# A change to a kernel

A Trainium2 kernel in Tile. Each change is traced through the code before it is run; then its result is given, and at the end why.

## The inputs

From the reference program:

~~~python
D_MODEL = 1024
BATCH = 1
SEQ = 256
DEPTH = 2
GRID_W = 64
CTX_LEN = 256
EPS = 1e-6
ROPE_BASE = 10000.0
ATTN_BLOCK = 128
A_HEADS = 4
A_DK = 128
A_DV = 128
A_WIDTH = A_HEADS * A_DK
HGRN_CHUNK = 16
B_HEADS = 4
B_HALF = 64
B_DV = 2 * B_HALF
B_WIDTH = B_HEADS * B_DV
EVEN_IN = 5 * A_WIDTH + 3 * B_WIDTH
C_HEADS = 16
C_KV_HEADS = 4
C_HEAD_DIM = 64
C_WINDOW = 128
ODD_IN = (C_HEADS + 2 * C_KV_HEADS) * C_HEAD_DIM
N_EXPERTS = 16
N_GROUPS = 4
EXPERTS_PER_GROUP = N_EXPERTS // N_GROUPS
TOP_K = 2
D_EXPERT = 1024
MOE_BLOCK = 128
N_EVEN = (DEPTH + 1) // 2
N_ODD = DEPTH // 2
F32 = jnp.float32
DEPTH_2 = 1
D_MIX = D_MODEL
ATTN_HEADS = 4
QK_NOPE_DIM = 128
QK_ROPE_DIM = 64
QK_HEAD_DIM = QK_NOPE_DIM + QK_ROPE_DIM
V_HEAD_DIM = 128
ATTN_WIDTH = ATTN_HEADS * V_HEAD_DIM
Q_LORA_RANK = 256
KV_LORA_RANK = 128
ROPE_THETA = 10000.0
Q_BLOCK = 128
LRU_WIDTH = D_MIX - ATTN_WIDTH
LRU_HEADS = 4
LRU_BLOCK = LRU_WIDTH // LRU_HEADS
CONV_WIDTH = 4
LRU_C = 8.0
D_FF_EXPERT = 256
def setup_inputs(seed=0):
    out = dict(first_inputs(seed))
    for name, value in second_inputs(seed + 1).items():
        if name != "x":
            out[name + "_2"] = value
    return out
def setup_inputs(seed=0):
    import zlib
    import numpy as np
    out = dict(_drawn_inputs(seed))
    spreads = {}
    factors = {'norm_mix_g': 2.769,
     'hgrn_lb_logits': 8.0,
     'hgrn_onorm_g': 4.229,
     'diff_subln_g': 3.317,
     'swa_sink': 64.0,
     'norm1_g_2': 3.122,
     'q_a_norm_2': 7.214,
     'kv_a_norm_2': 3.458,
     'q_norm_2': 8.0,
     'k_norm_2': 8.0,
     'lru_ba_2': 27.114,
     'lru_bx_2': 8.0,
     'attn_out_norm_2': 14.962,
     'lru_out_norm_2': 15.319,
     'b_router_group_2': 18.319,
     'b_router_expert_2': 27.913,
     'conv_b_2': 2.985,
     'norm2_g_2': 5.454}
    for name, (base, spread) in spreads.items():
        noise = np.random.default_rng([zlib.crc32(name.encode()), seed]).standard_normal(out[name].shape)
        drawn = base * np.exp(spread * noise) if base else spread * noise
        out[name] = __import__('jax').numpy.asarray(drawn.astype(out[name].dtype))
    for name, factor in factors.items():
        out[name] = (out[name] * factor).astype(out[name].dtype)
    return out
~~~

## The kernel

This version passes the check below. Parts that the changes do not touch are left out, as marked.

~~~python
import itertools
from contextlib import ExitStack
import numpy as np
import concourse.bass as bass
from concourse import mybir
from concourse.ap import AP
F32 = mybir.dt.float32
F32R = mybir.dt.float32r
BF16 = mybir.dt.bfloat16
I32 = mybir.dt.int32
U8 = mybir.dt.uint8
AF = mybir.ActivationFunctionType
ALU = mybir.AluOpType
AX = mybir.AxisListType
PSUM = bass.MemoryType.PSUM
DRAM = bass.MemoryType.DRAM
P = 128
D = 1024
KT = 8
# ... lines 20 to 30 left out
NVEC = 119, 176
NVR = 3
C_ID, C_TRI, C_SEL, C_GW, C_EW, C_TOK, C_E0 = 0, 128, 256, 258, 262, 294, 296
C_RK, C_LOW4, C_LOW8, C_ROW = 328, 344, 360, 424
NCST = 440
D_IOTA, D_SWA, D_CAUS, D_INV = 0, 512, 1024, 1152
D_HM, D_ROPE = 1184, 2208
NCS2 = 2848
PLAN = (96, 64, 96, 32) + (96, 64, 96, 64) + (96, 96, 64, 96) + (96, 64, 96, 64)
PLAN2 = (64,) * 12 + (32,) * 20
FIXED2 = 6
AHEAD = 4
# ... lines 43 to 48 stand in the diff
    p = np.arange(P)
    c[:, C_ID:C_ID + P] = np.eye(P)
    r = D_ROPE
    for m in range(P):
        b, q = divmod(m, 32)
        if q < 16:
            e[b * 32 + q + 16, r + m] = -1.0
        else:
            e[b * 32 + q - 16, r + m] = 1.0
    t = np.arange(256)
    half = 32
    inv = (1.0 / (np.float32(10000.0) ** (np.arange(0, half, 2, dtype=np.float32) / np.float32(half)))).astype(np.float32)
# ... lines 61 to 84 left out
    for rank, i in enumerate(place):
# ... lines 86 to 113 left out
class Columns:
    def __init__(self, x):
        self.t = [t.rearrange("p a d -> p (a d)").rearrange("p (k n) -> p k n", k=KT // 2) for t in x.t]
        self.shape = [P, KT, 512]
# ... lines 118 to 123 left out
class K:
    caps = (PLAN, 64, PLAN2)
    def __init__(self, tc, ins, out):
        self.tc, self.nc, self.I, self.out = tc, tc.nc, ins, out
        self.n = 0
        self.ac = {}
        self.nw2, self.nw4 = 10, 7
# ... lines 131 to 133 left out
    def t(self, pool, shape, tag, dt=F32, **kw):
        self.n += 1
        return pool.tile(list(shape), dt, name=f"{tag}_{self.n}", tag=tag, **kw)
    def pool(self, st, **kw):
        return st.enter_context(self.tc.tile_pool(**kw))
    def w2(self, pool, shape, dt=F32):
        return self.t(self.B or pool, shape, "w2", dt, bufs=self.nw2)
    def w4(self, pool, shape, dt=F32):
        return self.t(pool, shape, "w4", dt, bufs=self.nw4)
    def page(self, src, q=None):
        n = src.shape[2]
        m = 8 if n <= 256 else 4
        ws = []
        for i in range(0, KT, m):
            w = self.t(self.pg, [P, m, n], "pg")
            (q or self.nc.sync).dma_start(out=w, in_=src[:, i:i + m, :])
            ws.append(w)
        return Halves(ws)
    def setup(self, ctx, pages):
        tc, nc, I = self.tc, self.nc, self.I
        self.const = self.pool(ctx, name="const", bufs=1)
        self.pg = self.pool(ctx, name="pg", bufs=pages)
# ... lines 156 to 160 left out
        self.late = self.pool(ctx, name="late", bufs=1, reuse_waits="tile")
        self.xs = Tokens([self.const.tile([P, 2, D], F32, name="xs"), self.t(self.late, [P, 2, D], "pg")])
# ... lines 163 to 169 left out
    def vectors(self, ps, vr):
        nc = self.nc
        nc.scalar.dma_start(out=vr, in_=self.I["vecs"].rearrange("(a p) n -> p a n", a=NVR))
        tp = self.t(ps, [P, NVR, P], "tp")
# ... lines 174 to 179 left out
        self.st = self.const.tile([P, 2, KT, 32], F32, name="st")
        nc.vector.memset(self.st, 0.0)
        for i, (s, j) in enumerate(((0, 0), (0, 1), (1, 0))):
            nc.vector.tensor_tensor(out=self.st[:, s, :, j], in0=self.vc[:, i * 8:(i + 1) * 8],
                                    in1=sg[:, i * 8:(i + 1) * 8], op=ALU.mult)
    def ada_chunk(self, ps, which, j, parts):
        nc, I = self.nc, self.I
        w = I["ada_w"][which] if which < 2 else I["w_ada_2"]
        s = 0 if which < 2 else 1
        wt = self.page(w[j])
        pa = self.t(ps, [P, 512], "ad", bufs=1) if which == 2 and j >= 4 else self.t(ps, [P, 512], "mm")
        for kk in range(2):
            for g in range(4):
                k = g + 4 * kk
                nc.tensor.matmul(out=pa[32 * g:32 * g + 32, :], lhsT=self.st[:, s, k, :],
                                 rhs=wt[:, k, :], start=(kk == 0), stop=(kk == 1))
# ... lines 196 to 221 left out
    def as_row(self, ps, tag, which, v, who, row):
        nc = self.nc
        for half in range(2):
            pr = self.t(ps, [P, 512], tag)
# ... lines 226 to 243 left out
    def h_transposed(self, ps, pool, hT, tiles, acol, bcol, src=None):
# ... lines 245 to 275 left out
    def split(self, pool, w, tag, bufs, copy=None):
        nc = self.nc
        tags = [tag] * 2 if isinstance(tag, str) else tag
        bufs = [bufs] * 2 if isinstance(bufs, int) else bufs
# ... lines 280 to 331 left out
        tp = self.t(ps, [P, 4, P], "tp")
# ... lines 333 to 340 left out
    def hgrn_head(self, ps, A, hT, w, h, vt, yT):
# ... lines 342 to 366 left out
        nc.scalar.copy(out=Pm, in_=pd)
# ... lines 368 to 386 left out
        pg = self.proj_feat(ps, hT, w, 3 * P, 0, 512)
# ... lines 388 to 409 left out
        po = self.t(ps, [P, 4, P], "o", bufs=2)
# ... lines 411 to 421 left out
    def rope_t(self, ps, A, src, out):
        nc = self.nc
        pr = self.t(ps, [P, 256], "lv")
# ... lines 425 to 429 left out
    def diff_lambda(self):
# ... lines 431 to 433 left out
        pr = self.t(sm, [P, 2, 64], "dlp", bufs=1)
# ... lines 435 to 443 left out
    def diff_head(self, ps, A, hT, w, c0, h, vt, yT):
# ... lines 445 to 456 left out
        po = self.t(ps, [P, 4, P], "o", bufs=2)
        for ti in range(4):
            k0, nk = (0, 512) if ti < 2 else (256, 256)
            nt = nk // P
            pr, rc = [], []
            for m in range(2):
                sc = self.t(ps, [P, nk], "lv")
# ... lines 464 to 489 left out
    def out_proj(self, ps, A, yT, w, tiles, rows, layer, tmp=None, x0=None):
# ... lines 491 to 505 left out
    def end_B(self, st, n, name, h=True):
# ... lines 507 to 513 left out
        return self.pool(st, name=f"Y{name}", bufs=1, side="right", reuse_waits="tile")
# ... lines 515 to 522 left out
        nc, I = self.nc, self.I
# ... lines 524 to 554 left out
    def router(self, ps, A, layer, t):
        nc = self.nc
        x, w = self.xs[:, t, :], t // 2
        xT = self.w4(A, [P, KT, P])
        junk = self.w4(A, [P, D])
        ss = self.t(self.sm, [P, 1], "ss")
        nc.scalar.activation(out=junk, in_=x, func=AF.Square, accum_out=ss)
        nc.vector.tensor_scalar(out=ss, in0=ss, scalar1=1.0 / D, scalar2=EPS, op0=ALU.mult, op1=ALU.add)
        r = self.t(self.sm, [P, 1], f"rr{t}", bufs=1)
        nc.gpsimd.tensor_tensor(out=r, in0=ss, in1=self.nh[:, 0:1], op=ALU.pow)
        if self.h:
            hi, lo = (y[:, t, :] for y in self.h)
            nc.scalar.activation(out=hi, in_=x, func=AF.Copy, scale=r)
            nc.vector.scalar_tensor_tensor(out=lo, in0=x, scalar=r, in1=hi.bitcast(F32), op0=ALU.mult, op1=ALU.subtract)
        self.rr.append(r)
        for k4 in range(2):
# ... lines 571 to 574 left out
            (nc.vector.tensor_copy if k4 else nc.scalar.copy)(out=xT[:, k4 * 4:k4 * 4 + 4, :], in_=tp)
        nl = self.rb.shape[2]
        pl = self.t(ps, [P, nl], "lv")
# ... lines 578 to 580 left out
    def mixer0(self):
        tc, nc, I = self.tc, self.nc, self.I
        with ExitStack() as st:
            A = self.pool(st, name="A", bufs=2, reuse_waits="tile")
            parts = self.pool(st, name="parts", bufs=3, reuse_waits="tile")
            ps = self.pool(st, name="psA", bufs=2, space=PSUM, reuse_waits="tile")
            self.vectors(ps, self.w2(A, [P, NVR, P]))
            x0 = []
            for i in range(4):
                x = self.w4(A, [P, D])
# ... lines 591 to 598 left out
            def weights(src):
                return self.split(A, self.page(src), "wh", 3)
            vt, dv = (self.t(A, [P, 4, 512], n, bufs=1) for n in ("vt", "dv"))
            w = weights(I["w0a"][0])
            self.hm = self.t(A, [P, 8, P], "hm", U8, bufs=1)
            hm = self.w4(A, [P, 1024])
# ... lines 605 to 608 left out
            for t in range(4):
                nc.scalar.copy(out=vt[:, t, :], in_=self.proj_tok(ps, hT, t, w, 0, 512))
            yT = Columns(self.xs)
            hg, df = {}, {}
            def dval(_=0):
                w = weights(I["w0a"][1])
                for t in range(4):
                    nc.scalar.copy(out=dv[:, t, :], in_=self.proj_tok(ps, hT, t, w, 0, 512))
            def H(h):
                if h not in hg:
                    hg[h] = self.hgrn_head(ps, A, hT, weights(I["w0b"][h]), h, vt, yT)
                next(hg[h])
            def F(h):
                if h not in df:
                    df[h] = self.diff_head(ps, A, hT, weights(I["w0c"][h]), 0, h, dv, yT)
# ... lines 624 to 632 left out
            g1 = [self.as_row(ps, "lv", 0, 2, who, self.w4(A, [P, D])) for who in range(2)]
            x0 = []
            for i in range(4):
                x = self.w4(A, [P, D])
# ... lines 637 to 643 left out
    def mixer1(self):
        tc, nc, I = self.tc, self.nc, self.I
        with ExitStack() as st:
            self.nw4 = 5
            A = self.pool(st, name="A1", bufs=2, reuse_waits="tile")
            parts = self.pool(st, name="parts1", bufs=3, reuse_waits="tile")
            ps = self.pool(st, name="psA1", bufs=2, space=PSUM, reuse_waits="tile")
# ... lines 651 to 664 left out
            for b in range(2):
                pm = self.proj_feat(ps, hT, w, b * P, 0, 512)
                raw = self.w2(A, [P, 256])
                nc.scalar.copy(out=raw, in_=pm[:, 0:256])
                t = self.t(B, [P, 512], "kT")
                nc.scalar.copy(out=t[:, 256:512], in_=pm[:, 256:512])
# ... lines 671 to 673 left out
            for t in range(4):
                nc.scalar.copy(out=v[:, t, :], in_=self.proj_tok(ps, hT, t, w, 256, 256))
            yT = self.t(A, [P, KT, 256], "yT1", bufs=1)
            todo = [(w_, (v_, h_)) for w_, v_ in ((1, 4), (1, 3), (1, 5), (2, 1), (2, 0)) for h_ in range(2)]
            for b in range(8):
# ... lines 679 to 682 left out
                nc.scalar.copy(out=raw, in_=pm)
# ... lines 684 to 686 left out
                for _ in range((1, 1, 1, 1, 1, 1, 1, 1)[b]):
                    w_, v_ = todo.pop(0)
                    self.ada(ps, parts, w_, (v_,))
            for w_, v_ in todo:
                self.ada(ps, parts, w_, (v_,))
            Y = self.end_B(st, PA1, "1")
            self.ffn_gain(1)
            self.router_start(ps, A, 1)
            g1 = [self.as_row(ps, "lv", 1, 2, 0, self.w4(A, [P, D]))]
            wo = []
            for half in range(2):
                w = self.page(I["w1o"][half])
                wo.append(self.split(A, w, "wh", 4))
            self.out_proj(ps, A, self.split_y(Y, yT, ("y0", "y1")), wo, range(2), g1, 1, lambda: self.t(parts, [P, 512], "part"))
    def swa_block(self, ps, A, q, k, v, b, sink, nsink, swa, yT):
        nc = self.nc
        heads = [(b // 4) * 8 + (b % 4) + 4 * m for m in range(2)]
# ... lines 704 to 714 stand in the diff
                nc.vector.reduce_max(out=mx, in_=sc, axis=AX.X)
                self.ts(nb[:, m, t:t + 1], mx, -0.125, ALU.mult, nsink[:, h:h + 1], ALU.min)
                p_ = self.w2(A, [P, 512])
                nc.scalar.activation(out=p_, in_=sc, func=AF.Exp, scale=0.125, bias=nb[:, m, t:t + 1], accum_out=sm[:, m, t:t + 1])
                pr.append(p_)
        es = self.t(self.sm, [P, 2, 2], "es4")
        for m in range(2):
            nc.scalar.activation(out=es[:, m, :], in_=nb[:, m, :], func=AF.Exp, bias=sink[:, heads[m]:heads[m] + 1])
# ... lines 723 to 733 stand in the diff
                    nc.scalar.activation(out=x, in_=x, func=AF.Copy, scale=sm[:, m, t:t + 1])
# ... lines 735 to 743 stand in the diff
        nc, I, A = self.nc, self.I, self.sm
        pi_ = self.t(A, [P, 2], "pos_i", I32, bufs=1)
        nc.sync.dma_start(out=pi_, in_=I["positions_2"].rearrange("o (t p) -> p (o t)", p=P), allow_slow_non_contiguous=True)
        pf = self.t(A, [P, 2], "pos_f", bufs=1)
        nc.vector.tensor_copy(pf, pi_)
        inv = tmp[:, 0:32]
        nc.sync.dma_start(out=inv, in_=I["cst2"][:, D_INV:D_INV + 32])
        ang, k = (tmp[:, i:i + 64].rearrange("p (t n) -> p t n", t=2) for i in (32, 96))
        self.tt(ang, inv.unsqueeze(1).to_broadcast([P, 2, 32]), pf.unsqueeze(2).to_broadcast([P, 2, 32]), ALU.mult)
        magic = 12582912.0
        def parts_of(m):
            c, rest = [], m
            for _ in range(2):
                f, e = np.frexp(rest)
                hi = float(np.ldexp(np.round(f * 4096.0), int(e) - 12))
                c.append(hi)
                rest -= hi
            return c + [float(np.float32(rest))]
        def less(x, m, shift):
            self.ts(k, x, float(1.0 / m), ALU.mult, shift, ALU.add)
# ... lines 764 to 770 left out
        for i, (shift, add) in enumerate(((0.25, np.pi / 2), (0.0, 0.0))):
# ... lines 772 to 774 left out
            if add:
                self.ts(x, x, float(add), ALU.add)
# ... lines 777 to 793 left out
    def rope_tok(self, A, x, c, s, out):
        n = x.shape[1]
# ... lines 796 to 803 left out
    def mixer2(self):
        tc, nc, I = self.tc, self.nc, self.I
        self.nw2, self.nw4 = 5, 3
        with ExitStack() as st:
            A = self.pool(st, name="A2", bufs=2, reuse_waits="tile")
            ps = self.pool(st, name="psA2", bufs=2, space=PSUM, reuse_waits="tile")
            B = self.begin_B("B2")
            row = self.t(self.pg, [P, D], "pg")
# ... lines 812 to 814 left out
            wkvb = self.t(B, [P, D], "wkvb", bufs=1)
            nc.sync.dma_start(out=row, in_=I["final_norm_g"].unsqueeze(0).broadcast_to([P, D]))
# ... lines 817 to 822 left out
            posb = self.t(B, [P, 256], "posb", I32, bufs=1)
# ... lines 824 to 829 left out
            xg = self.t(A, [P, 2, D], "mT", bufs=1)
            junk = self.t(A, [P, 2, D], "qkT", bufs=1)
            xn, rs = [], []
            for t in range(2):
                x = self.xs[:, t, :]
# ... lines 835 to 837 left out
                for i, src in enumerate((x, g)):
                    nc.scalar.activation(out=junk[:, t, :], in_=src, func=AF.Square, accum_out=ss[:, i:i + 1])
                ms = self.t(self.sm, [P, 2], "ms2f", bufs=2)
                self.ts(ms, ss, 1.0 / D, ALU.mult)
# ... lines 842 to 845 left out
                n = self.w4(A, [P, D])
# ... lines 847 to 850 left out
            for t in range(2):
                nc.scalar.activation(out=self.xs[:, t, :], in_=xg[:, t, :], func=AF.Copy, scale=rs[t][:, 0:1])
# ... lines 853 to 855 left out
            for t in range(2):
                nc.scalar.copy(out=lat[:, t, :], in_=self.proj_tok(ps, hT, t, w0, 0, 448))
# ... lines 858 to 865 left out
            todo = iter(ada[0:3] + [lru, None, None, *ada[3:4], lru, None, *ada[4:5], lru, *ada[5:], wo, wo])
            def fill(n=1):
                for f in itertools.islice(todo, n):
# ... lines 869 to 872 left out
            Y = self.end_B(st, PA2, "2", h=False)
            self.ffn_gain(2)
            self.router_start(ps, A, 2)
            g1 = [self.as_row(ps, "lv", 2, 2, 0, self.w4(A, [P, D]))]
            self.out_proj(ps, A, self.split_y(A, mT, ("qkT", "aux")), wos, range(2), g1, 2, lambda: self.t(Y, [P, 512], "t", bufs=2))
    def mla(self, ps, A, B, lat, wqb, wkvb, qn, kn, caus, mT, fill):
# ... lines 879 to 881 left out
        for t in range(2):
            for (c0, n, v) in ((0, 256, V_QA), (256, P, V_KVA)):
                x = lat[:, t, c0:c0 + n]
# ... lines 885 to 887 left out
                for b in range(n // P):
                    tp = self.t(ps, [P, P], "tp")
                    nc.tensor.transpose(tp, xn[:, b * P:(b + 1) * P], self.idn)
                    nc.scalar.activation(out=qaT[:, c0 // P + b, t * P:(t + 1) * P], in_=tp, func=AF.Copy,
                                         scale=self.vc[:, v + b:v + b + 1])
# ... lines 893 to 906 left out
        for t in range(2):
            ts_ = slice(t * P, (t + 1) * P)
            for w in range(2):
# ... lines 910 to 912 left out
                src, pes = [], None
# ... lines 914 to 957 left out
        scale = 192.0 ** -0.5
        for t in range(2):
# ... lines 960 to 963 left out
            po = self.t(ps, [P, 4, P], "o", bufs=1)
            s_ = self.t(self.sm, [P, 4], "s4", bufs=2)
            for h0 in range(2):
                sc = self.t(ps, [P, nh, nk], "lv")
# ... lines 968 to 986 left out
                pT = self.w2(A, [P, nh, t + 1, P])
# ... lines 988 to 1012 left out
    def lru(self, ps, A, B, hT, gl, wg, posb, mT):
# ... lines 1014 to 1026 left out
        for b0 in (0, 2):
# ... lines 1028 to 1061 left out
        for b0, xc, r, a2 in gates:
            nc.scalar.activation(out=a2, in_=a2, func=AF.Sqrt, scale=-1.0, bias=1.0)
        for b0, xc, r, a2 in gates:
# ... lines 1065 to 1080 left out
        pr = self.t(ps, [P, 2, P], "lv")
# ... lines 1082 to 1088 left out
    def tt(self, out, a, b, op):
        self.nc.vector.tensor_tensor(out=out, in0=a, in1=b, op=op)
    def ts(self, out, a, s1, op0, s2=None, op1=None):
        if s2 is None:
            self.nc.vector.tensor_scalar(out=out, in0=a, scalar1=s1, scalar2=None, op0=op0)
        else:
            self.nc.vector.tensor_scalar(out=out, in0=a, scalar1=s1, scalar2=s2, op0=op0, op1=op1)
    def first_max(self, R, c, weights, tag):
        nt, n = c.shape[1], c.shape[2]
# ... lines 1098 to 1119 left out
        nt, m = goh.shape[1], E // ng
# ... lines 1121 to 1127 left out
    def route_sigmoid(self, R, L, nt, normed):
# ... lines 1129 to 1135 left out
        pr = self.t(R, [P, nt * 4, 6], "prs")
# ... lines 1137 to 1142 left out
        goh, _ = self.first_max(R, gs, self.cst[:, C_GW:C_GW + 4], "goh")
        rk = self.ranks(R, sg, 4)
        oh = self.chosen(R, rk, goh, E, 4)
        def weights():
            wt = self.t(R, [P, 2, nt], "wt")
            tmp = self.t(R, [P, 2, nt, E], "tmp")
            self.tt(tmp, oh, aff.unsqueeze(1).to_broadcast([P, 2, nt, E]), ALU.mult)
            nc.vector.reduce_sum(out=wt, in_=tmp, axis=AX.X)
            s = self.t(R, [P, nt], "ws")
            self.tt(s, wt[:, 0, :], wt[:, 1, :], ALU.add)
            nc.vector.reciprocal(out=s, in_=s)
            self.tt(wt, wt, s.unsqueeze(1).to_broadcast([P, 2, nt]), ALU.mult)
            return wt
        return oh, weights
    def route_softmax(self, R, L, nt, normed):
# ... lines 1158 to 1164 left out
        def weights():
            gl = self.t(R, [P, nt, 4], "gl")
            self.tt(gl, L[:, :, 0:4], mg.unsqueeze(2).to_broadcast([P, nt, 4]), ALU.subtract)
            nc.scalar.activation(out=gl, in_=gl, func=AF.Exp)
            gp = self.t(R, [P, nt], "gp")
            nc.vector.reduce_sum(out=gp, in_=gl, axis=AX.X)
            tmp = self.t(R, [P, 2, nt, E], "tmp")
            self.tt(tmp, oh, el.unsqueeze(1).to_broadcast([P, 2, nt, E]), ALU.mult)
            m = self.t(R, [P, 2, nt], "em")
            nc.vector.reduce_sum(out=m, in_=tmp, axis=AX.X)
            e = self.t(R, [P, nt], "ee")
            self.tt(e, m[:, 1, :], m[:, 0, :], ALU.subtract)
            nc.scalar.activation(out=e, in_=e, func=AF.Exp)
            s = self.t(R, [P, nt], "ws")
            nc.vector.scalar_tensor_tensor(out=s, in0=e, scalar=1.0, in1=gp, op0=ALU.add, op1=ALU.mult)
            wt = self.t(R, [P, 2, nt], "wt")
            nc.vector.reciprocal(out=wt[:, 0, :], in_=s)
            self.tt(wt[:, 1, :], wt[:, 0, :], e, ALU.mult)
            return wt
# ... lines 1184 to 1187 left out
    def slots(self, ps, R, oh, nt, E, plan):
        nc = self.nc
        M = self.t(R, [P, nt, E], "M", BF16)
        self.tt(M, oh[:, 0], oh[:, 1], ALU.add)
        pr = self.t(ps, [P, nt + 1, E], "x")
# ... lines 1193 to 1202 left out
        base, cap = self.t(R, [P, E], "base"), self.t(R, [P, E], "cap")
# ... lines 1204 to 1249 left out
    def pick(self, R, oh, g, tag):
        _, _, nt, E = oh.shape
# ... lines 1252 to 1260 left out
        at = self.t(R, [E, E], "at")
# ... lines 1262 to 1270 left out
    def beyond(self, R, oh, info, nt, E, plan, ob):
        nc = self.nc
        rank, base, cap, _ = info
# ... lines 1274 to 1299 left out
    def gather(self, s, G, sl, base, n, xT):
        nc, nt, ps = self.nc, s.nt, s.ps
        a = self.ac[s.layer]
        oh = []
        for t in range(nt):
# ... lines 1305 to 1308 left out
            else:
                self.tt(b, sl[:, :, t], base.to_broadcast([P, 2]), ALU.subtract)
            m = self.t(G, [P, n], "oha")
# ... lines 1312 to 1314 left out
        if nt == 4:
# ... lines 1316 to 1318 left out
            kind = self.t(G, [P, n], "kind")
            nc.scalar.copy(out=kind, in_=pc)
        yield
        for k in range(KT):
            px = self.t(ps, [P, nt // 2, n], "x")
            for w in range(nt // 2):
                ops = [(x[:, t, k * P:(k + 1) * P], oh[t]) for t in (2 * w, 2 * w + 1) for x in s.h]
                for i, (l_, r_) in enumerate(ops):
                    nc.tensor.matmul(out=px[:, w, :], lhsT=l_, rhs=r_, start=(i == 0), stop=(i == len(ops) - 1))
            o = xT[:, k, 0:n]
            if nt == 4 or k % 2:
                nc.scalar.activation(out=o, in_=px[:, 0, :], func=AF.Identity, scale=a[:, 4, k, 0:1], bias=a[:, 3, k, 0:1])
# ... lines 1331 to 1336 left out
            yield
    def block(self, s, base):
        nc, M = self.nc, s.M
        sid = self.t(self.sm, [P, 1], "sid")
        if isinstance(base, int):
            self.ts(sid, self.cst[:, C_TOK:C_TOK + 1], float(base), ALU.add)
        else:
            self.tt(sid, self.cst[:, C_TOK:C_TOK + 1], base, ALU.add)
        n = s.nt * P
        a = self.t(M, [P, n], "sa", bufs=1)
        self.ts(a, s.rows[0], sid, ALU.is_equal)
        S = self.t(M, [P, n], "S", F32R)
        nc.vector.scalar_tensor_tensor(out=S, in0=s.rows[1], scalar=sid, in1=a, op0=ALU.is_equal, op1=ALU.add)
        w = self.t(self.sm, [P, 2], "sw")
        for j in range(2):
            a = self.t(M, [P, n], "sa", bufs=1)
# ... lines 1353 to 1356 left out
        hi, lo = (self.t(M, [P, D], "w4", F32R, bufs=s.nw4) for _ in range(2))
        if base == 0 and s.pad:
            for y in (hi, lo):
                nc.scalar.activation(out=y[0:s.pad, :], in_=self.cst[0:s.pad, 0:1].to_broadcast([s.pad, D]), func=AF.Copy, scale=0.0)
        return S, wc, hi, lo
    def put(self, s, src, s0, c0):
        nc = self.nc
        n, w = src.shape
        d = 0
        while d < n:
            b, o = divmod(s0 + d, P)
            m = min(n - d, 32 if o % 64 else P - o)
            if b not in s.blk:
                s.blk[b] = self.block(s, s.base if s.base is not None else b * P)
            S, wc, hi, lo = s.blk[b]
            x, h = src[d:d + m, :], hi[o:o + m, c0:c0 + w]
            nc.scalar.activation(out=h, in_=x, func=AF.Copy, scale=wc[o:o + m, :])
            nc.vector.scalar_tensor_tensor(out=lo[o:o + m, c0:c0 + w], in0=x, scalar=wc[o:o + m, :], in1=h.bitcast(F32),
                                           op0=ALU.mult, op1=ALU.subtract)
            d += m
    def scatter(self, s, blocks, n=P, last=False):
        nc = self.nc
        parts = []
        for i, b in enumerate(blocks):
# ... lines 1381 to 1383 left out
        for t in range(s.nt):
            for h in range(2):
                cols = slice(h * 512, (h + 1) * 512)
                px = self.t(s.ps, [P, 512], "x")
                for i, (S, y, m) in enumerate(parts):
                    nc.tensor.matmul(out=px, lhsT=S[0:m, t * P:(t + 1) * P], rhs=y[0:m, cols], start=(i == 0), stop=(i == len(parts) - 1))
                x = self.t(s.M, [P, 512], "t")
                self.tt(x, px, s.g2[t // 2][:, cols], ALU.mult)
                o = self.xs[:, t, cols]
                (nc.vector if last and h else nc.gpsimd).tensor_tensor(out=o, in0=o, in1=x, op=ALU.add)
                yield
    def expert_wide(self, s, src, x64, x32, s0):
        nc, ps, M = self.nc, s.ps, s.M
        pg, pu = (self.t(ps, [P, 512], f"gu{i}", bufs=1) for i in range(2)) if x64 else (None, None)
        pq = self.t(ps, [P, 512], "gu2", bufs=1) if x32 else None
        m64 = 32 if x32 else 64
        for k2 in range(0, KT, 2):
            if s.base is None:
                ws = [self.wpage([P, 2, D]) for _ in range(2)]
                for i, w in enumerate(ws):
                    nc.sync.dma_start(out=w, in_=src[0][k2 // 2, i])
                rows = [[w[:, kk, :] for w in ws] for kk in range(2)]
            s.need(min(k2 + AHEAD, KT))
            for kk in range(2):
                k = k2 + kk
                if s.base is None:
                    wk = rows[kk]
                else:
                    w = self.wpage([P, 2, D])
                    for i in range(2):
                        nc.sync.dma_start(out=w[:, i, :], in_=src[0][k // 2, i, :, k % 2, :])
                    wk = [w[:, i, :] for i in range(2)]
                f = dict(start=(k == 0), stop=(k == KT - 1))
                for w, o in zip(wk, (pg, pu)) if x64 else ():
                    for q in range(0, P, m64):
                        g, r = divmod(q, 64)
                        nc.tensor.matmul(out=o[q:q + m64, :], lhsT=x64[0][:, k, x64[1] + r:x64[1] + r + m64],
                                         rhs=w[:, 512 * g:512 * g + 512], **f)
                if x32:
                    for q in range(4):
                        nc.tensor.matmul(out=pq[32 * q:32 * q + 32, :], lhsT=x32[0][:, k, x32[1]:x32[1] + 32],
                                         rhs=wk[q // 2][:, 512 * (q % 2):512 * (q % 2) + 512], **f)
            s.work()
        def hidden(n, gate, up, tag):
            hd = self.t(M, [P, 512], "hid", bufs=1)
# ... lines 1429 to 1434 left out
            ht = self.t(M, [P, 4, n], f"hT{n}", bufs=1)
# ... lines 1436 to 1438 left out
        h64 = hidden(P, pg, pu, "tp") if x64 else None
        h32 = hidden(64, pq[0:64, :], pq[64:P, :], "py2") if x32 else None
        py = self.t(ps, [P, 512], "py", bufs=1) if x64 else None
        p2 = self.t(ps, [P, 256], "py2", bufs=1) if x32 else None
        for k2 in range(0, KT, 2):
            w = self.wpage([P, 2, D])
            nc.sync.dma_start(out=w, in_=src[1][k2 // 2])
            for kk in range(2):
                g, b = divmod(k2 + kk, 4)
                f = dict(start=(k2 + kk == 0), stop=(k2 + kk == KT - 1))
                for q in range(0, P, m64) if x64 else ():
                    h, r = divmod(q, 64)
                    nc.tensor.matmul(out=py[q:q + m64, :], lhsT=h64[:, b, 64 * g + r:64 * g + r + m64],
                                     rhs=w[:, kk, 512 * h:512 * h + 512], **f)
                if x32:
                    for q in range(4):
                        nc.tensor.matmul(out=p2[32 * q:32 * q + 32, :], lhsT=h32[:, b, 32 * g:32 * g + 32],
# ... lines 1456 to 1466 stand in the diff
        r = min(P // ne, 64)
        n = r * ne
        pg = self.t(ps, [P, 512], "gu0", bufs=2)
        s.need(KT)
        for i in range(2):
            ws = []
            for src in srcs:
                w = self.wpage([P, KT, 256])
                nc.sync.dma_start(out=w, in_=src[0][i])
                ws.append(w)
            for k in range(KT):
                for e in range(ne):
                    nc.tensor.matmul(out=pg[r * e:r * e + r, 256 * i:256 * i + 256], lhsT=xT[:, k, c0 + r * e:c0 + r * e + r],
# ... lines 1480 to 1482 left out
        hd = self.t(M, [P, 256], "hid")
        nc.scalar.activation(out=hd[0:n], in_=pg[0:n, 0:256], func=AF.Silu)
        self.tt(hd[0:n], hd[0:n], pg[0:n, 256:512], ALU.mult)
        yield
        tp = self.t(ps, [P, 2, n], "tp", bufs=1)
        for b in range(2):
            nc.tensor.transpose(tp[:, b, :], hd[0:n, b * P:(b + 1) * P], self.idn[0:n, 0:n])
        ht = self.t(M, [P, 2, n], "hT64", bufs=1)
# ... lines 1491 to 1493 left out
        py = [self.t(ps, [P, 512], f"py{h}", bufs=1) for h in range(2)]
        wd = []
        for src in srcs:
            w = self.wpage([P, 2, D])
            nc.sync.dma_start(out=w, in_=src[1])
            wd.append(w)
        for h in range(2):
            for b in range(2):
                for e in range(ne):
                    nc.tensor.matmul(out=py[h][r * e:r * e + r, :], lhsT=ht[:, b, r * e:r * e + r],
                                     rhs=wd[e][:, b, 512 * h:512 * h + 512], start=(b == 0), stop=(b == 1))
            self.put(s, py[h][0:n, :], s0, 512 * h)
    def wpage(self, shape):
        self.wn += 1
        p = self.pools[self.wn % len(self.pools)]
        return self.t(p, shape, "pg")
    def moe(self, layer, plan, npages):
        tc, nc, I = self.tc, self.nc, self.I
        nt = 4 if layer == 0 else 2
        E = 32 if layer == 2 else 16
        ob = 64
        plan = plan if isinstance(plan, tuple) else (plan,) * E
        nw = nt // 2
        with ExitStack() as st:
            M = self.pool(st, name=f"M{layer}", bufs=2, reuse_waits="tile")
            G = self.pool(st, name=f"G{layer}", bufs=1, reuse_waits="tile")
            P2 = self.pool(st, name=f"P{layer}", bufs=npages, reuse_waits="tile") if npages else None
            ps = self.pool(st, name=f"psM{layer}", bufs=2, space=PSUM, reuse_waits="tile")
            self.own = self.ahead + [P2] * npages
            self.pools = self.ahead + [self.late] * (layer > 0) + [self.pg] * self.npg + [P2] * npages
            if self.ahead:
                st.enter_context(self.stB)
                self.ahead = []
# ... lines 1527 to 1532 stand in the diff
                p += units[-1][1]
            step = (3, 4, 2)[layer]
            cuts = [0, *range(1 if layer == 0 else step, len(units), step), len(units)]
            rounds = [units[a:b] for a, b in zip(cuts, cuts[1:])]
            bases = [s.pad + sum(plan[:p]) for p in range(E + 1)]
            spans = [(bases[r[0][0]], bases[sum(r[-1])]) for r in rounds]
            nx = max(b - a for a, b in spans)
            self.iota = self.t(G, [P, nx], "iota")
            e0 = self.cst[:, C_E0:C_E0 + 32]
            if layer == 2:
                self.ones32 = self.t(G, [P, E], "ones32")
# ... lines 1544 to 1547 left out
            L = self.L
            def normed():
                s.h, self.h = self.h, None
                missing = () if s.h else range(nt)
                s.h = s.h or tuple(self.t(M, [P, nt, D], f"h{i}", F32R, bufs=1) for i in range(2))
                for t in missing:
                    x = self.t(M, [P, D], "w4", bufs=s.nw4)
                    nc.scalar.activation(out=x, in_=self.xs[:, t, :], func=AF.Copy, scale=self.rr[t])
                    nc.scalar.copy(out=s.h[0][:, t, :], in_=x)
                    nc.gpsimd.tensor_tensor(out=s.h[1][:, t, :], in0=x, in1=s.h[0][:, t, :].bitcast(F32), op=ALU.subtract)
            oh, weights = (self.route_sigmoid if layer < 2 else self.route_softmax)(G, L, nt, normed)
            sl, info = self.slots(ps, G, oh, nt, E, plan)
            s.g2 = [self.as_row(ps, "x", layer, 5, w, self.t(M, [P, D], "w4", bufs=s.nw4)) for w in range(nw)]
            s.ei = self.places(s, G, info[3], E) if info[3] is not None else None
            s.rows = self.slot_rows(s, (sl[:, 0, :], sl[:, 1, :]), ("tp", "py0") if layer == 2 else None)
            if nt == 4:
                s.ones = self.t(G, [P, P], "ones", F32R)
                nc.vector.tensor_copy(s.ones, self.ones_b)
                s.ds = self.t(G, [P, KT], "ds")
                self.tt(s.ds, self.ac[0][:, 3, :, 1], self.ac[0][:, 3, :, 0], ALU.subtract)
            srcs = [I[n][layer] for n in ("moe_gu", "moe_d")] if layer < 2 else [I[n] for n in ("moe2_gu", "moe2_d")]
            def matrices(p):
                if info[3] is None or p < (FIXED2 if layer == 2 else 1):
# ... lines 1571 to 1573 left out
                return self.of_expert(srcs, e)
            xts = []
            def xtile():
                return self.t(M, [P, KT, nx], "xT")
            def fill(span):
                b0, b1 = span
                xts.append(xtile())
                return self.gather(s, G, sl, b0, min(max(b1 - b0, 192), nx), xts[-1])
            def need(k):
                while s.got < k:
                    next(s.todo[0])
# ... lines 1585 to 1591 stand in the diff
            late = []
            s.todo = [None, None]
            def work():
                for g in s.todo:
                    if g:
                        next(g, None)
            def finish(i):
                if s.todo[i]:
                    for _ in s.todo[i]:
                        pass
                s.todo[i] = None
# ... lines 1603 to 1608 stand in the diff
                    s.todo[1] = self.scatter(s, b, n - b[-1] * P if last else P, last)
                    done = (b[-1] + 1) * P
            s.todo[0] = itertools.chain(*[fill(x) for x in spans[:2]])
            for i, r in enumerate(rounds):
                if i:
                    finish(0)
                    if i + 1 < len(rounds):
                        s.todo[0] = fill(spans[i + 1])
                for p, ne in r:
                    b0 = bases[p]
                    xT, c0 = xts[i], b0 - spans[i][0]
                    if layer == 2:
                        late.append((self.expert_narrow(s, [matrices(q) for q in range(p, p + ne)], xT, c0, b0), p + ne))
                        next(late[-1][0])
                    else:
                        n64 = plan[p] // 64 * 64
                        self.expert_wide(s, matrices(p), (xT, c0) if n64 else None, (xT, c0 + n64) if plan[p] % 64 else None, b0)
                        late.append(((), p + 1))
                    while len(late) > (layer == 2 and p + ne < E):
                        g, e = late.pop(0)
                        for _ in g:
                            pass
                        scatter_to(bases[e], e == E)
                    if layer == 1 and p == 1:
                        self.early2(self.t(M, [P, 512], "t"))
            finish(1)
            slo, end, nbl = self.beyond(G, oh, info, nt, E, plan, ob)
            self.overflow(s, G, slo, end, nbl, E, ob, srcs, xtile)
    def slot_rows(self, s, cols, tags=None):
        out = []
        for i, src in enumerate(cols):
            pr = self.t(s.ps, [P, s.nt, P], tags[i], bufs=1) if tags else self.t(s.ps, [P, s.nt, P], "x")
            for t in range(s.nt):
                self.nc.tensor.matmul(out=pr[:, t, :], lhsT=src[:, t:t + 1].to_broadcast([P, P]), rhs=self.idn, start=True, stop=True)
            r = self.t(s.M, [P, s.nt * P], f"row{self.nrow % 4}", bufs=1)
            self.nrow += 1
            self.nc.scalar.copy(out=r, in_=pr.rearrange("p t n -> p (t n)"))
# ... lines 1646 to 1648 left out
    def of_expert(srcs, e):
        one = {6: "o a m p k n -> (o a) m p k n", 5: "o a p k n -> (o a) p k n", 4: "o p k n -> (o p) k n"}
        return [s_[bass.ds(e, 1)].rearrange(one[len(s_.shape)]) for s_ in srcs]
    def overflow(self, s, G, slo, end, nbl, E, ob, srcs, xtile):
# ... lines 1653 to 1655 left out
        it = self.t(G, [P, 1], "it")
        nc.vector.memset(it, 0.0)
        self.pools = self.own
        with tc.If(n > 0):
            s.rows = self.slot_rows(s, (slo[:, 0, :], slo[:, 1, :])) + s.rows[2:]
            with tc.For_i(0, n, 1) as i:
                ge = self.t(G, [P, E], "ge")
                self.tt(ge, end, it.to_broadcast([P, E]), ALU.is_le)
                ef = self.t(G, [P, 1], "ef")
                nc.vector.reduce_sum(out=ef, in_=ge, axis=AX.X)
                ei = self.t(G, [P, 1], "ei", I32)
# ... lines 1667 to 1669 left out
                s.base = self.t(G, [P, 1], "obase")
                self.ts(s.base, it, float(ob), ALU.mult)
                xT = xtile()
                for _ in self.gather(s, G, slo, s.base, ob, xT):
                    pass
                s.got = KT
                src = self.of_expert(srcs, e)
                if s.layer < 2:
                    self.expert_wide(s, src, (xT, 0), None, 0)
                else:
                    for _ in self.expert_narrow(s, [src], xT, 0, 0):
                        pass
                for _ in self.scatter(s, [0], ob):
                    pass
                self.ts(it, it, 1.0, ALU.add)
def body(tc, ins, out):
    with ExitStack() as ctx:
# ... lines 1687 to 1694 left out
        for t in range(2):
            tc.nc.sync.dma_start(out=out.rearrange("o (t p) d -> p (o t) d", p=P)[:, t, :], in_=k.xs[:, t, :])
def prepare(inputs):
# ... lines 1698 to 1714 left out
    def cols(x, n):
        x = x.reshape(*x.shape[:-2], KT, P, x.shape[-1] // n, n)
        return np.ascontiguousarray(np.moveaxis(x, (-2, -3, -4), (-4, -3, -2)))
    def pairs(x):
        x = x.reshape(*x.shape[:-2], x.shape[-2] // (2 * P), 2, P, x.shape[-1])
# ... lines 1720 to 1725 left out
    d["moe2_d"] = np.ascontiguousarray(a["w_down_2"][0].reshape(32, 2, P, D).transpose(0, 2, 1, 3))
# ... lines 1727 to 1731 left out
    w = np.concatenate([w[:, :D][:, perm], w[:, D:]], 1).reshape(KT, P, 3, 512)
# ... lines 1733 to 1743 left out
def kernel(**inputs):
# ... lines 1745 to 1749 left out
    ins = {n: nc.dram_tensor(f"in_{n}_dram", a.shape, mybir.dt.from_np(a.dtype), kind="ExternalInput").ap()
           for n, a in arrays.items()}
    out = nc.dram_tensor("out_0_dram", (1, 256, D), F32, kind="ExternalOutput").ap()
# ... lines 1753 to 1756 left out
~~~

## The check

Each version is built for the chip and then run in the instruction-level simulator with its race detector on. The run must end, and the outputs must be finite and agree with the reference within bounds. A version can fail by a data race, a semaphore race, a deadlock, NaN or inf, wrong values, a read of memory that it has not written, or a refusal by the build. The simulator fills memory that was never written with NaN and refuses most reads of bytes that still belong to an earlier tile. Tile gives a tile its slot at its first write; tiles of one tag take their slots in the order in which the code first writes them, while other ready work may be reordered; a deadlock over slots is found when the kernel is built. The race detector takes semaphore waits and drains, with what follows from them, as order. Queue order serves between TensorE's matmuls and transposes, except in the row-tile case below; on another engine it does not order a compute instruction's write after an earlier compute instruction's read, whatever the distance. It also counts as data races, when nothing orders them, two engines on one PSUM bank and 32-partition quadrant, reads included; two matmuls from different row tiles of one tiling mode into one bank and quadrant; and two Pool instructions in which different Q7 cores both read or both write the same 16 partitions, the cores being counted from each operand's start partition. A wait on an engine's compute instruction covers its earlier compute instructions. Most reads of SBUF or PSUM bytes last written under another tensor's name are refused, padding included.

## Change 1, to the kernel above

~~~diff
--- before.py
+++ after.py
@@ -43,6 +43,7 @@
 PA1 = 4
 PA2 = 7
 FAR = 65536.0
+FAR0 = 1024
 def _consts():
     c = np.zeros((P, NCST), np.float32)
     e = np.zeros((P, NCS2), np.float32)
@@ -704,11 +705,12 @@
         nb = self.t(self.sm, [P, 2, 2], "nb4")
         sm = self.t(self.sm, [P, 2, 2], "sm4")
         pr = []
-        for m in range(2):
-            h = heads[m]
-            for t in range(2):
-                sc = self.t(ps, [P, 512], "lv")
+        for t in range(2):
+            scs = [self.t(ps, [P, 512], "lv") for _ in range(2)]
+            for m, sc in enumerate(scs):
                 nc.tensor.matmul(out=sc, lhsT=q[64 * m:64 * m + 64, t * P:(t + 1) * P], rhs=k[64 * m:64 * m + 64, :], start=True, stop=True)
+            for m, sc in enumerate(scs):
+                h = heads[m]
                 c = (1 - t) * P
                 self.tt(sc[:, c:c + P], sc[:, c:c + P], swa[:, t * P:t * P + P], ALU.add)
                 mx = self.t(self.sm, [P, 1], "mx")
@@ -723,11 +725,10 @@
         self.tt(sm, sm, es, ALU.add)
         nc.vector.reciprocal(out=sm, in_=sm)
         po = self.t(ps, [P, 256], "o", bufs=1)
-        for m in range(2):
-            kh = (b // 4) * 2 + m
-            pT = self.w4(A, [P, 4, 256])
-            for t in range(2):
-                x = pr[2 * m + t]
+        pT = [self.w4(A, [P, 4, 256]) for _ in range(2)]
+        for t in range(2):
+            for m in range(2):
+                x = pr[2 * t + m]
                 if t:
                     self.ts(x, x, sm[:, m, t:t + 1], ALU.mult)
                 else:
@@ -735,9 +736,11 @@
                 tp = self.t(ps, [P, 4, P], "tp")
                 for j in range(4):
                     nc.tensor.transpose(tp[:, j, :], x[:, j * P:(j + 1) * P], self.idn)
-                (nc.vector.tensor_copy if t else nc.scalar.copy)(out=pT[:, :, t * P:(t + 1) * P], in_=tp)
-            for j in range(4):
-                nc.tensor.matmul(out=po[64 * m:64 * m + 64, :], lhsT=v[:, j, 64 * kh:64 * kh + 64], rhs=pT[:, j, :],
+                (nc.vector.tensor_copy if t else nc.scalar.copy)(out=pT[m][:, :, t * P:(t + 1) * P], in_=tp)
+        for j in range(4):
+            for m in range(2):
+                kh = (b // 4) * 2 + m
+                nc.tensor.matmul(out=po[64 * m:64 * m + 64, :], lhsT=v[:, j, 64 * kh:64 * kh + 64], rhs=pT[m][:, j, :],
                                  start=(j == 0), stop=(j == 3))
         nc.vector.tensor_copy(yT[:, b, :], po)
     def early2(self, tmp):
@@ -1456,11 +1459,41 @@
                                          rhs=w[:, kk, 256 * q:256 * q + 256], **f)
             s.work()
         s.ready()
-        for h in range(2) if x64 else ():
-            self.put(s, py[64 * h:64 * h + 64, :], s0, 512 * h)
-        if x32:
-            for q in range(4):
-                self.put(s, p2[32 * q:32 * q + 32, :], s0 + (64 if x64 else 0), 256 * q)
+        st = None
+        for src, r, b0, c0 in ((py, 64, s0, 0), (p2, 32, s0 + (64 if x64 else 0), 512)):
+            if src is None:
+                continue
+            n = src.shape[1]
+            if s.base is None and b0 < s.far:
+                st = st if st is not None else self.t(M, [P, D], "w4", bufs=s.nw4)
+                nc.scalar.copy(out=st[:, c0:c0 + n], in_=src)
+                for q in range(P // r):
+                    nc.scalar.dma_start(out=s.y[b0:b0 + r, n * q:n * q + n], in_=st[r * q:r * q + r, c0:c0 + n])
+            else:
+                for q in range(P // r):
+                    self.put(s, src[r * q:r * q + r, :], b0, n * q)
+    def combine(self, s, G, sl, xtile):
+        nc, nt = self.nc, s.nt
+        c, f = self.t(G, [P, 2, nt], "cbc"), self.t(G, [P, 2, nt], "cbf")
+        i = self.t(G, [P, 2, nt], "cbi", I32)
+        self.ts(c, sl, s.far - 1.0, ALU.min)
+        nc.vector.tensor_copy(i, c)
+        self.ts(f, sl, float(s.far), ALU.is_lt)
+        self.tt(f, f, s.wt, ALU.mult)
+        for t in range(nt):
+            y = xtile().rearrange("p k n -> p (k n)")[:, 0:2 * D]
+            a, b = y[:, 0:D], y[:, D:2 * D]
+            for j, o in enumerate((a, b)):
+                nc.gpsimd.indirect_dma_start(out=o, out_offset=None, in_=s.y,
+                                             in_offset=bass.IndirectOffsetOnAxis(ap=i[:, j, t:t + 1], axis=0))
+            yield
+            nc.scalar.activation(out=a, in_=a, func=AF.Copy, scale=f[:, 0, t:t + 1])
+            nc.vector.scalar_tensor_tensor(out=a, in0=b, scalar=f[:, 1, t:t + 1], in1=a, op0=ALU.mult, op1=ALU.add)
+            yield
+            self.tt(a, a, s.g2[t // 2], ALU.mult)
+            o = self.xs[:, t, :]
+            nc.gpsimd.tensor_tensor(out=o, in0=o, in1=a, op=ALU.add)
+            yield
     def expert_narrow(self, s, srcs, xT, c0, s0):
         nc, ps, M = self.nc, s.ps, s.M
         ne = len(srcs)
@@ -1527,6 +1560,9 @@
             s = type("S", (), {})()
             s.M, s.ps, s.nt, s.layer, s.blk, s.base, s.nw4 = M, ps, nt, layer, {}, None, (6, 3, 3)[layer]
             s.pad = self.pad(plan)
+            s.far = FAR0 if layer == 0 else 0
+            if s.far:
+                s.y = self.pool(st, name="Y", bufs=1, space=DRAM).tile([s.far, D], F32, name="y")
             units, p = [], 0
             while p < E:
                 units.append((p, P // plan[p] if layer == 2 else 1))
@@ -1585,7 +1621,7 @@
             def ready():
                 if len(s.rows) > 2:
                     return
-                wt = weights()
+                wt = s.wt = weights()
                 s.rows += self.slot_rows(s, (wt[:, 0, :], wt[:, 1, :]))
             s.ready = ready
             done = 0
@@ -1603,6 +1639,12 @@
             s.work, s.need, s.got = work, need, 0
             def scatter_to(n, last=False):
                 nonlocal done
+                if done < s.far:
+                    if n < s.far:
+                        return
+                    finish(0)
+                    s.todo[1] = self.combine(s, G, sl, xtile)
+                    done = s.far
                 b = range(done // P, -(-n // P) if last else n // P)
                 if b:
                     finish(1)
~~~

### Trace

**Step 1. The hunks in order.**
- `FAR0 = 1024`: a constant, used in `moe` for layer 0.
- `swa_block`, scores: loops become t outer, m inner. Both "lv" tiles of a t are filled before either is evacuated, and `pr` is now ordered 2t+m.
- `swa_block`, output: two "w4" `pT` tiles are live together. The `po` matmuls interleave m inside j.
- `expert_wide` tail: for slots below `s.far`, a "w4" tile `st` and ACT-queue DMAs into the DRAM tile `s.y`; otherwise `put`.
- `combine`: new tags cbc, cbf, cbi in G, two indirect loads per t into an "xT" tile, then a weighted sum into `xs`.
- `moe`: `s.far`, DRAM pool "Y", `s.wt`, and a new branch in `scatter_to`.

**Step 2. Scores in `swa_block`.** Can the two matmuls meet in one bank? For m=0 they read partitions 0:64, for m=1 partitions 64:128, so they are different row tiles and may overlap. Each output is its own [P, 512] fp32 tile, 2048 bytes, one full bank. `ps` has `bufs=2`, so the two are different banks.

At t=1, `scs[0]` takes a slot whose t=0 tile was read by `reduce_max` on VectorE and `Exp` on ScalarE. Its matmul waits for those readers, and they come after the earlier matmul, so no write from the other row tile is still open in that bank. Two live tiles against two slots does not block: the t=0 tiles are evacuated by instructions that precede the t=1 writes.

**Step 3. Indices after the reorder.** Append order is (t0,m0), (t0,m1), (t1,m0), (t1,m1). The consumer takes `x = pr[2 * t + m]`; (t=1,m=0) gives 2, which is right. `nb[:, m, t:t + 1]`, `sm[:, m, t:t + 1]` and `h = heads[m]` follow m and t individually. Four `p_` tiles are live against `nw2` = 10, as before.

**Step 4. The output matmuls.** Does m=1's `start` destroy m=0's partial sum, now that the groups are open together? The order is (j0,m0) start, (j0,m1) start, (j1,m0), and so on. The m=0 group writes partitions 0:64, quadrants 0 and 1; m=1 writes 64:128, quadrants 2 and 3. The Trainium skill's PSUM page says that a `first_mm` clears bits over the bank times the quadrants written, and that groups in different quadrants are independent. Both contract over 128 partitions, so the row tile is common and only the column tile differs. The sums survive.

`pT[m]` gets both t halves before the j loop, so every column read is written. Two tiles of [P, 4, 256] are live; `mixer1` sets `nw4 = 5`. Which other w4 tiles are held in its omitted lines cannot be seen; the visible `g1` comes later.

**Step 5. Slot arithmetic in layer 0.** `PLAN` has prefix sums 0, 96, 160, 256, 288, 384, 448, 544, 608, 704, 800, 864, 960, 1056, 1120, 1216, 1280. `self.pad` is not printed. The total 1280 is ten blocks of 128; a pad of 0 is consistent with that.

With pad 0, does a store straddle row 1024?
- Expert 0: rows 0:64 from `py`, 64:96 from `p2`.
- Expert 3, plan 32: `x64` is None, `py` is None and skipped, and `p2` goes to 256:288.
- Expert 12, base 960: `py` fills 960:1024, and `p2` has `b0` = 1024, not below 1024, so it goes to `put`, block 8.

The border falls exactly between the two parts. A nonzero pad of 32 would make the former 992:1056, out of bounds, but no printed line gives that pad.

**Step 6. Contents of `s.y`.** `py` is [P, 512] with r=64: q=0 goes to columns 0:512, q=1 to 512:1024, as the removed `put(..., 512 * h)` did. `p2` is [P, 256] with r=32: four quarters at 256q. Every row below 1024 gets all 1024 columns. `st` columns 0:512 and 512:768 are fully written by `nc.scalar.copy` before the DMAs read them. ScalarE may read PSUM, and the DMA reads SBUF.

**Step 7. The "w4" slots.** Layer 0 has six. `s.g2` holds two to the end. `st` takes one per expert and frees it once its DMAs finish. Block 8 takes hi and lo at expert 12, after `st`. Expert 14 covers 1120:1216, so block 9 opens while 8 is live: two plus four is six. By then no later `st` exists, since experts 13 to 15 only `put`. The earlier `st` waits on nothing but its DMAs, so no cycle forms.

**Step 8. `scatter_to` by hand.** For e=1, n=96: `done` 0 < 1024 and n < 1024, return. It stays so through e=12, n=960. At e=13, n=1056: `finish(0)`, `s.todo[1]` becomes the generator (it was None), `done` = 1024, and b = range(8, 8) is empty. At e=14, n=1120, empty. At e=15, n=1216, range(8, 9): `finish(1)` runs first, then block 8 is scattered. At e=16, last, range(9, 10). Each of blocks 8 and 9 is scattered once.

For layers 1 and 2 `s.far` is 0, so `done < 0` is false and `b0 < 0` is false; the old path remains. In `overflow` `s.base` is not None, hence `put`.

**Step 9. `combine` and the "xT" tag.** Rounds hold experts 0, 1-3, 4-6, 7-9, 10-12, 13-15; span widths are 96, 192, 256, 256, 256, 224. So `nx` = 256, and KT*nx = 2048 = 2*D exactly, enough for `[:, 0:2 * D]`.

Two slots: is there a deadlock? At e=13, `xts[4]` has had its last matmul issued, and `finish(0)` has forced the remaining writes of `xts[5]`. The first y takes the slot of `xts[4]`; each later y follows the last use of the y before it. `xts[5]` keeps the other slot through expert 15. No wait points backwards.

Does the early `finish(0)` break `need`? Round 5 calls `finish(0)` at its start in any case, and no fill follows, so the state is the same.

**Step 10. Values.** `s.wt` is set in `ready()` by expert 0, before `combine`. Rows 0 and 2 of `s.rows` pair `sl[:, 0]` with `wt[:, 0]`, and `f[:, j, t]` pairs alike. Slots from 1024 up, or far away, clamp to row 1023, which is written and finite, with f = 0. Slots below 1024 leave through `combine`, others through blocks 8 and 9, overflow ones through `slo`. Nothing counts twice. The int32 cast of values below 1024 is exact.

**Step 11. Engines and order.** The gather is issued from GpSimd, which the skill's DMA page requires for indirect transfers. It reads DRAM through `s.y`; the tile's name carries the dependency on all ACT-queue stores, so the gather waits for their completion semaphores. `scalar_tensor_tensor` has two SBUF inputs, both at partition 0. The GpSimd add touches no PSUM. G grows by three tiles of 32 bytes per partition.

**Step 12. Weighing.** No fault follows from the printed lines. The riskiest access is the indirect read of `s.y`, closed by `if n < s.far: return` with `self.ts(c, sl, s.far - 1.0, ALU.min)`: it starts only after rows up to 1023 are stored, and stays inside them. What remains open is the unseen pad, the held w4 tiles of `mixer1`, and the builder's acceptance of the DRAM tile as a gather source. The forecast is a pass.

Verdict before the run: it passes the check (chance of passing: 78 in 100).

### Result

The version passed the check.

## Why change 1 passed

A near version deadlocked:

~~~text
DeadlockException: Deadlock detected!
Tile pg_1886_9555 (needed by I-9556, InstDMACopy from kernel.py::1448) is waiting for a slot of tag 'pg' of pool 'late' (bufs=1); all of that tag's slots are held by pg_1_70.
Tile h0_1233_6621 (needed by I-6625, InstDMACopy from kernel.py::1486) is waiting for a slot of tag 'h0' of pool 'M0' (bufs=1); all of that tag's slots are held by h0_739_3415.
Tile h1_1234_6622 (needed by I-6628, InstDMACopy from kernel.py::1486) is waiting for a slot of tag 'h1' of pool 'M0' (bufs=1); all of that tag's slots are held by h1_740_3416.
[cut]
~~~

From that version to this one:

~~~diff
--- before.py
+++ after.py
@@ -1473,5 +1473,5 @@
                 for q in range(P // r):
                     self.put(s, src[r * q:r * q + r, :], b0, n * q)
-    def combine(self, s, G, sl):
+    def combine(self, s, G, sl, xtile):
         nc, nt = self.nc, s.nt
         c, f = self.t(G, [P, 2, nt], "cbc"), self.t(G, [P, 2, nt], "cbf")
@@ -1481,12 +1481,11 @@
         self.ts(f, sl, float(s.far), ALU.is_lt)
         self.tt(f, f, s.wt, ALU.mult)
-        ys = [self.t(s.M, [P, nt, D], f"h{j}", bufs=1) for j in range(2)]
         for t in range(nt):
-            for j in range(2):
-                nc.gpsimd.indirect_dma_start(out=ys[j][:, t, :], out_offset=None, in_=s.y,
+            y = xtile().rearrange("p k n -> p (k n)")[:, 0:2 * D]
+            a, b = y[:, 0:D], y[:, D:2 * D]
+            for j, o in enumerate((a, b)):
+                nc.gpsimd.indirect_dma_start(out=o, out_offset=None, in_=s.y,
                                              in_offset=bass.IndirectOffsetOnAxis(ap=i[:, j, t:t + 1], axis=0))
-        yield
-        for t in range(nt):
-            a, b = (y[:, t, :] for y in ys)
+            yield
             nc.scalar.activation(out=a, in_=a, func=AF.Copy, scale=f[:, 0, t:t + 1])
             nc.vector.scalar_tensor_tensor(out=a, in0=b, scalar=f[:, 1, t:t + 1], in1=a, op0=ALU.mult, op1=ALU.add)
@@ -1644,5 +1643,6 @@
                     if n < s.far:
                         return
-                    s.todo[1] = self.combine(s, G, sl)
+                    finish(0)
+                    s.todo[1] = self.combine(s, G, sl, xtile)
                     done = s.far
                 b = range(done // P, -(-n // P) if last else n // P)
~~~

The easiest place to break was the slot that `combine` loads into. The near version took `ys` from tags `h0` and `h1` of M, with `bufs=1`. Those slots hold `s.h`, made in `normed()`. `s.h` is not finished when the last span has been gathered: `overflow`, traced after the loop, calls `self.gather(s, G, slo, s.base, ob, xT)`, whose `ops` read `s.h` again.

So `ys` had to be written before a later reader of `s.h`, while `s.h` could be released only after that reader. The message says this: h0_1233_6621 and h1_1234_6622, needed by I-6625 and I-6628, wait on h0_739_3415 and h1_740_3416. The `late` wait on pg_1_70 is likely a consequence, since `combine`'s adds into `xs` never happen.

Now `y = xtile()...` uses "xT" with two slots. `scatter_to(1056)` follows expert 12, the last user of `xts[4]`; `xts[5]` keeps the other slot, and each later `y` follows its predecessor's final read. `overflow` makes a new `xtile()`, so no older "xT" tile has a reader after the loop. The early `finish(0)` only repeats what round 5 does first, since `combine` runs lazily. The deciding rule is the stated release rule: a tile's slot is freed after all its accessors.

On a chip. No chip run of this version is shown, and a pass in the simulator leaves that open.

The trace in hindsight. The forecast was right. Step 9 decided it: experts 10-12 end round 4, so `xts[4]` is finished, and `nx` = 256 gives 8 * 256 = 2048 = 2 * D.

The trace did not mention that `overflow` gathers from `s.h` again, which is why "xT" is safe where `h0` and `h1` were not. Step 12 ranked the indirect read of `s.y` above the slot order.

Step 5 rested on the unprinted `self.pad`, step 4 on `mixer1`'s omitted w4 tiles, and step 10 on the omitted part of `slots`. The pass settles, for the build and this run, the w4 supply and the DRAM tile as a gather source; it shows no store past row 1023.

To carry over. When a change stages data in an existing `bufs=1` tag, look for every later reader of the tile holding that slot, including code traced after the main loop such as `overflow`; a reader placed after the new write that cannot be reordered ahead of it makes a slot deadlock.
